# A change to a kernel

A Trainium2 kernel in raw Bass. Each change is traced through the code before it is run; then its result is given, and at the end why.

## The inputs

From the reference program:

~~~python
D_MODEL = 1024
BATCH = 1
SEQ = 256
DEPTH = 1
N_MEM = 256
EPS = 1e-6
FOX_HEADS = 8
FOX_HEAD_DIM = 64
FOX_WIDTH = FOX_HEADS * FOX_HEAD_DIM
Q_BLOCK = 128
GDN_HEADS = 4
GDN_HEAD_DIM = 128
GDN_WIDTH = GDN_HEADS * GDN_HEAD_DIM
CONV_WIDTH = 4
CHUNK = 64
MIX_WIDTH = FOX_WIDTH + GDN_WIDTH
IN_PROJ_SIZES = (FOX_WIDTH, FOX_WIDTH, FOX_WIDTH, FOX_HEADS,
                 GDN_WIDTH, GDN_WIDTH, GDN_WIDTH, GDN_WIDTH, GDN_HEADS, GDN_HEADS)
IN_PROJ_WIDTH = sum(IN_PROJ_SIZES)
SPLIT_POINTS = tuple(np.cumsum(IN_PROJ_SIZES)[:-1].tolist())
MEM_HEADS = 4
MEM_HEAD_DIM = D_MODEL // MEM_HEADS
D_FF = 2816
FFN_RESIDUAL_WEIGHT = 0.5
CONV_WIDTH_2 = D_MODEL
CONV_TAPS = 31
DIFF_HEADS = 8
DIFF_HEAD_DIM = 64
DIFF_V_DIM = 2 * DIFF_HEAD_DIM
QK_WIDTH = DIFF_HEADS * 2 * DIFF_HEAD_DIM
ATTN_WIDTH = DIFF_HEADS * DIFF_V_DIM
ROPE_THETA = 500000.0
ROPE_DIM = DIFF_HEAD_DIM // 4
IN_SIZES = (CONV_WIDTH_2, CONV_WIDTH_2, QK_WIDTH, QK_WIDTH, ATTN_WIDTH, D_MODEL, D_MODEL)
def setup_inputs(seed=0):
    out = dict(first_inputs(seed))
    for name, value in second_inputs(seed + 1).items():
        if name != "x":
            out[name + "_2"] = value
    return out
def setup_inputs(seed=0):
    import zlib
    import numpy as np
    out = dict(_drawn_inputs(seed))
    spreads = {}
    factors = {'ffn1_post_norm': 3.338,
     'gdn_out_norm': 3.304,
     'mix_post_norm': 2.901,
     'mem_pre_norm': 3.858,
     'mem_kv_norm': 2.733,
     'mem_post_norm': 3.343,
     'ffn2_pre_norm': 4.346,
     'ffn2_post_norm': 6.842,
     'norm1_g_2': 6.874,
     'conv_dw_b_2': 64.0,
     'conv_ln_g_2': 43.695,
     'conv_ln_b_2': 64.0,
     'b_pw2_2': 64.0,
     'q_norm_g_2': 8.0,
     'k_norm_g_2': 8.0,
     'lambda_q1_2': 64.0,
     'lambda_k1_2': 64.0,
     'lambda_q2_2': 8.0,
     'lambda_k2_2': 8.0,
     'subln_g_2': 39.775,
     'norm2_g_2': 6.784,
     'router_bias_2': 8.0}
    for name, (base, spread) in spreads.items():
        noise = np.random.default_rng([zlib.crc32(name.encode()), seed]).standard_normal(out[name].shape)
        drawn = base * np.exp(spread * noise) if base else spread * noise
        out[name] = __import__('jax').numpy.asarray(drawn.astype(out[name].dtype))
    for name, factor in factors.items():
        out[name] = (out[name] * factor).astype(out[name].dtype)
    return out
~~~

## The kernel

This version passes the check below. Parts that the changes do not touch are left out, as marked.

~~~python
from contextlib import ExitStack
import math
import numpy as np
import concourse.bass as bass
from concourse import mybir
F32 = mybir.dt.float32
F32R = mybir.dt.float32r
I32 = mybir.dt.int32
ALU = mybir.AluOpType
ACT = mybir.ActivationFunctionType
AX = mybir.AxisListType
P = 128
D = 1024
DC = D // P
S = 256
T = S // P
EPS = 1e-6
D_FF = 2816
FB = 256
NF = D_FF // FB
N_EXP = 64
NS = 4
SLOT = DC * 512 + 2 * D
LOADS = 3
PEEL = 2
STAGES = "ABCDEF"
NEG = -1e30
LEVELS = 6
ARENA = 16448
class Steps:
    def __init__(self, eng, own):
        self.eng, self.own, self.count = eng, own, {}
    def __call__(self, ins, sem=None):
        sem = self.own if sem is None else sem
        self.count[sem.name] = self.count.get(sem.name, 0) + 1
        ins.then_inc(sem, 1)
        self.eng.wait_ge(sem, self.count[sem.name])
class Queue:
    def __init__(self, eng, full, free):
        self.eng, self.full, self.free, self.n = eng, full, free, 0
    def fill(self):
        if self.n >= 8:
            self.eng.wait_ge(self.free, self.n - 7)
        self.n += 1
        return (self.n - 1) % 8
    def take(self):
        self.n += 1
        self.eng.wait_ge(self.full, self.n)
        return (self.n - 1) % 8
    def emptied(self):
        if self.n:
            self.eng.wait_ge(self.free, self.n)
# ... lines 53 to 65 left out
def program(nc, A, out, ctx):
    sems = {}
    def sem(name):
        if name not in sems:
            sems[name] = ctx.enter_context(nc.semaphore(name))
        return sems[name]
    def sb(name, shape, dt=F32):
        return ctx.enter_context(nc.sbuf_tensor(name, shape, dt))
    ring = [sb(f"ring{i}", [P, SLOT]) for i in range(NS)]
    wide = [r[:, 0:DC * 512].rearrange("p (c n) -> p c n", c=DC) for r in ring]
    down = [r[:, DC * 512:SLOT].rearrange("p (f n) -> p f n", f=2) for r in ring]
    h = sb("h", [P, T, D])
    xn = sb("xn", [P, T, D])
    xT = sb("xT", [P, DC, S])
    ident = sb("ident", [P, P])
    tri1 = sb("tri1", [P, 2 * P])
    tri, ones = tri1[:, 0:P], tri1[:, P:2 * P]
    tri_chunk = sb("tri_chunk", [P, P])
    ones_chunk = sb("ones_chunk", [P, P])
    causal = sb("causal", [P, P])
    causal_chunk = sb("causal_chunk", [P, P])
    levels = sb("levels", [P, LEVELS, P])
    earlier = sb("earlier", [P, 8, 8])
    eps = sb("eps", [P, 1])
    stat = sb("stat", [P, 32])
    sm = sb("sm", [P, 528])
    gainb = [sb(f"gainb{i}", [P, D]) for i in range(2)]
# ... lines 93 to 99 stand in the diff
        names = "abcd"[:len(shape)]
        if len(shape) > 1:
            v = v.rearrange(f"p ({' '.join(names)}) -> p {' '.join(names)}",
                            **{k: s for k, s in zip(names, shape)})
        return v
    def carve(start, *shape):
        end = start + int(np.prod(shape))
        assert end <= ARENA, (start, shape)
        return view(arena, start, shape), end
    def every(ap, *shape):
        for _ in shape:
            ap = ap.unsqueeze(1)
        return ap.to_broadcast([ap.shape[0], *shape, ap.shape[-1]])
    def along(ap, n):
        ap = ap.unsqueeze(len(ap.shape))
        return ap.to_broadcast([*ap.shape[:-1], n])
    psum_full, psum_free = sem("psum_full"), sem("psum_free")
    loaded = [sem(f"slot_loaded{i}") for i in range(NS)]
    v_step, a_step, g_step = sem("vector_step"), sem("scalar_step"), sem("gpsimd_step")
    x_loaded, params_loaded, consts = sem("x_loaded"), sem("params_loaded"), sem("consts_made")
    operands_set = sem("operands_set")
    scalar_in = sem("scalar_input_set")
    scalar_out = sem("scalar_output_set")
    gain_loaded = [sem(f"gain_loaded{i}") for i in range(2)]
    gain_used = sem("gain_used")
    out_done = sem("out_done")
    release = []
    handed = []
    passed = []
    class Pe:
# ... lines 130 to 132 left out
        def slot(self):
            b = self.block
            self.block += 1
            self.eng.wait_ge(loaded[b % NS], 16 * LOADS * (b // NS + 1))
            return b % NS
        def get(self):
            self.sets += 1
            self.eng.wait_ge(operands_set, self.sets)
        def released(self):
            release.append((psum_full, self.q.n))
    class Vec:
# ... lines 144 to 147 left out
        def feed(self):
            self.eng.sem_inc(operands_set, 1)
        def ask(self):
            self.eng.sem_inc(scalar_in, 1)
# ... lines 152 to 173 left out
    class Act:
# ... lines 175 to 177 left out
        def get(self):
            self.ins += 1
            self.eng.wait_ge(scalar_in, self.ins)
        def put(self):
            self.eng.sem_inc(scalar_out, 1)
        def take(self):
            b, full = passed[self.own]
            self.own += 1
            self.eng.wait_ge(psum_full, full)
            return b
        def taken(self):
            self.eng.wait_ge(psum_free, passed[self.own - 1][1])
        def bank(self):
# ... lines 191 to 216 left out
    def vec_residual(v, banks, weight):
# ... lines 218 to 222 left out
        for t in range(T):
            for n in range(2):
                at = slice(n * 512, (n + 1) * 512)
# ... lines 226 to 230 left out
    def vec_to_features(v, dst, chunks, gain=None, tell=True):
# ... lines 232 to 242 left out
    def pe_to_features(pe, src, chunks):
        for c in range(0, chunks, 2):
# ... lines 245 to 249 left out
            ins.then_inc(psum_full, 1)
# ... lines 251 to 253 left out
    def pe_tokens(pe, lhs, n=512, bias=None):
        w = wide[pe.slot()]
        for t in range(T):
# ... lines 257 to 262 left out
            ins.then_inc(psum_full, 1)
        pe.released()
    def pe_features(pe, rhs):
        w = wide[pe.slot()]
        for f in range(0, 4, 2):
# ... lines 268 to 273 left out
            ins.then_inc(psum_full, 1)
        pe.released()
    def pe_product(pe, lhs):
        for _ in range(2):
# ... lines 278 to 285 left out
    def weight(name):
        w = A[name]
        return w.rearrange("l d n -> (l d) n") if len(w.shape) == 3 else w
    def by_feature(name, lo, n=512, natural=False):
        how = "(c p) n -> p c n" if natural else "(p c) n -> p c n"
        return weight(name).rearrange(how, c=DC)[:, :, lo:lo + n]
    class Sp:
        def __init__(self, eng):
            self.eng, self.block = eng, 0
        def load(self, parts):
            b = self.block
            self.block += 1
            if b >= NS:
                self.eng.wait_ge(*release[b - NS])
            pairs = parts(b % NS)
            assert len(pairs) == LOADS
            for dst, src in pairs:
                self.eng.dma_start(dst, src).then_inc(loaded[b % NS], 16)
        def project(self, name, lo, n=512, natural=False):
            src = by_feature(name, lo, n, natural)
            self.load(lambda s: [(wide[s][:, a:b, 0:n], src[:, a:b, :])
                                 for a, b in ((0, 3), (3, 6), (6, 8))])
    ff_sg, ff_end = carve(0, 2, S)
    ff_tmp, ff_end = carve(ff_end, 2, S)
    gate_rows, ff_end = carve(ff_end, NS, S)
    addr = {t: nc.lookup_mloc(x).addr for t, x in (("arena", arena), ("xn", xn), ("xT", xT))}
    def parts_at(name, where, start, *shape):
        return nc.alloc_sbuf_tensor_at(name, [P, *shape], F32R, offset=addr[where] + 4 * start)
# ... lines 314 to 329 left out
    def ff_sems(tag):
        return [sem(f"{tag}_{x}") for x in ("gu_full", "silu_set", "hidden_set", "down_done")]
    def ff_weight_sems(tag):
        return [[sem(f"{tag}_{x}{p}") for p in range(3)] for x in ("high_set", "low_set")]
    def vec_cut_x(v):
        v.do(v.eng.tensor_copy(x_high[:], xT[:]))
        v.do(v.eng.tensor_tensor(x_low[:], xT[:], x_high[:].bitcast(F32), ALU.subtract))
        v.feed()
    def pe_ff(pe, tag, n):
        gu_full, _, hidden_set, down_done = ff_sems(tag)
        _, low_set = ff_weight_sems(tag)
        pe.get()
        pe.q.emptied()
        def second(a, j, first, last):
            b = a + NS * j
            pe.eng.wait_ge(hidden_set, 2 * b + 2)
            pe.eng.wait_ge(low_set[2], b + 1)
            for f in range(2):
                for t in range(T):
                    for i, (w, x) in enumerate(PAIRS):
                        for m in range(2):
                            ins = pe.eng.matmul(
                                ff_bank(t, m)[:], ff_h[x][:, a % 2, f, t * P:(t + 1) * P],
                                ff_w[2][w][:, f, m * 512:(m + 1) * 512],
                                start=first and f == 0 and i == 0,
                                stop=last and f == 1 and i == 2, skip_group_check=True)
            ins.then_inc(down_done, 1)
        for a, j in rounds(pe.eng, n, PEEL):
            b = a + NS * j
            if a >= PEEL:
                pe.eng.wait_ge(hidden_set, 2 * b - 2)
            for f in range(2):
                pe.eng.wait_ge(low_set[f], b + 1)
                bank = ps[4 + 2 * (a % 2) + f]
                for k in range(2):
                    for c in range(DC):
                        for i, (w, x) in enumerate(PAIRS):
                            ins = pe.eng.matmul(bank[:, k * S:(k + 1) * S],
                                                ff_w[f][w][:, c, k, :], (x_high, x_low)[x][:, c, :],
                                                start=c == 0 and i == 0,
                                                stop=c == DC - 1 and i == 2,
                                                skip_group_check=True)
                ins.then_inc(gu_full, 1)
            if a >= 1:
                second(a - 1, j, a == 1, False)
        second(n - 1, 0, False, True)
        release.extend((low_set[2], i + 1) for i in range(n))
        pe.block += n
    def act_ff(ac, tag, n, base):
        gu_full, silu_set, hidden_set, down_done = ff_sems(tag)
        high_set, _ = ff_weight_sems(tag)
        def cut(a, j, p):
            s = (base + a) % NS
            ac.eng.activation(ff_w[p][0][:], raw_piece(s, p), ACT.Copy).then_inc(high_set[p], 1)
        def arrived(a, j):
            ac.eng.wait_ge(loaded[(base + a) % NS], 16 * LOADS * ((base + a) // NS + 1 + j))
        ac.get()
        arrived(0, 0)
        cut(0, 0, 0)
        cut(0, 0, 1)
        for a, j in rounds(ac.eng, n, PEEL):
            b = a + NS * j
            more = a + 1 < n
            for f in range(2):
                ac.eng.wait_ge(gu_full, 2 * b + f + 1)
                if a >= 1:
                    ac.eng.wait_ge(hidden_set, 2 * b + f - 1)
                ac.eng.activation(ff_sg[:, f, :], ps[4 + 2 * (a % 2) + f][:, 0:S],
                                  ACT.Silu).then_inc(silu_set, 1)
                if more:
                    if f == 0:
                        arrived(a + 1, j)
                    cut(a + 1, j, f)
            if a >= 1:
                ac.eng.wait_ge(down_done, b)
            cut(a, j, 2)
    def vec_ff(v, tag, n, base, gate_loaded=None):
        _, silu_set, hidden_set, down_done = ff_sems(tag)
        high_set, low_set = ff_weight_sems(tag)
        hidden_step = sem(f"{tag}_hidden_step")
        v.ask()
        def cut(a, j, p):
            v.eng.wait_ge(high_set[p], a + NS * j + 1)
            v.eng.tensor_tensor(ff_w[p][1][:], raw_piece((base + a) % NS, p),
                                ff_w[p][0][:].bitcast(F32), ALU.subtract).then_inc(low_set[p], 1)
# ... lines 415 to 446 left out
        base = []
# ... lines 448 to 480 left out
    STAGE_PARTS = {"A": dense("ffn1", 0), "D": dense("ffn2", 4)}
    FH, FD = 8, 64
    GH, GD, CH = 4, 128, 64
# ... lines 484 to 504 left out
        softT, _ = carve(0, 3 * FH, P)
# ... lines 506 to 945 left out
    def memory():
        MH, HC = 4, 2
# ... lines 948 to 1040 left out
            def take(dst, n):
                for c in range(0, DC, 2):
                    b = v.q.take()
                    do(e.tensor_copy(dst[:, c:c + 2, :], view(ps[b], 0, (2, S))), psum_free)
# ... lines 1045 to 1104 left out
    BIAS0 = ARENA - D
    bias_rows, _ = carve(BIAS0, D)
    bias_loaded = sem("bias_rows_loaded")
# ... lines 1108 to 1111 left out
    def pe_mod(pe, which, parts, halves=(0, 1)):
# ... lines 1113 to 1129 left out
    def vec_mod_parts(v, parts, halves=(0, 1)):
# ... lines 1131 to 1163 left out
    def hybrid():
        TAPS, MAPS, HD, HEADS = 31, 16, 64, 8
# ... lines 1166 to 1214 left out
        def pool_part(eng, g, gains_before):
# ... lines 1216 to 1218 left out
            eng.dma_start(bias_rows[0:6], A["b_ada_2"].rearrange("l (j n) -> (l j) n", j=6))\
               .then_inc(bias_loaded, 16)
            eng.dma_start(bias_rows[6:7], A["b_pw2_2"]).then_inc(bias_loaded, 16)
# ... lines 1222 to 1224 left out
        def pe_part(pe):
            mm, tr = pe.eng.matmul, pe.eng.transpose
            pe.get()
            pe.eng.wait_ge(bias_loaded, 32)
# ... lines 1229 to 1237 left out
            ins.then_inc(psum_full, 1)
# ... lines 1239 to 1246 left out
            for t in range(T):
                for c in range(0, DC, 4):
# ... lines 1249 to 1252 left out
                    ins.then_inc(psum_full, 1)
# ... lines 1254 to 1263 left out
            for t in range(T):
                kw = (t + 1) * P
                for maps in bank_heads(t, MAPS):
# ... lines 1267 to 1272 left out
                    ins.then_inc(psum_full, 1)
            for t in range(T):
                pe.get()
                blocks = [(hd, k) for hd in range(HEADS) for k in range(t + 1)]
                for i in range(0, len(blocks), 4):
# ... lines 1278 to 1281 left out
                    ins.then_inc(psum_full, 1)
                pe.get()
                for h0 in range(0, HEADS, 4):
# ... lines 1285 to 1290 left out
                    ins.then_inc(psum_full, 1)
# ... lines 1292 to 1296 left out
        def vec_part(v):
            e, do = v.eng, v.do
            tt, ts, cp, stt = e.tensor_tensor, e.tensor_scalar, e.tensor_copy, \
# ... lines 1300 to 1314 left out
            left = 2 * math.pi
            for bits in (2.0 ** -5, 2.0 ** -15, None):
                part = float(np.float32(left)) if bits is None else round(left / bits) * bits
# ... lines 1318 to 1347 left out
            for n, (i, c) in enumerate(steps):
                src = u[:, c, i:i + S]
# ... lines 1350 to 1360 left out
            for i in range(2):
                at = slice(i * T, (i + 1) * T)
# ... lines 1363 to 1461 left out
        def act_part(a):
# ... lines 1463 to 1474 left out
            for i in range(3):
                for n in range(2):
                    for t in range(T):
                        b = a.take()
                        dst = qk[:, i * T + t, n * 8:(n + 1) * 8, :] if i < 2 else \
                            val[:, t, n * 512:(n + 1) * 512]
                        src = view(ps[b], 0, (8, HD)) if i < 2 else ps[b][:]
                        f(dst, src, ACT.Copy).then_inc(psum_free, 1)
# ... lines 1483 to 1495 left out
            for c in range(0, DC, 2):
                bank = a.bank()
# ... lines 1498 to 1514 left out
        def gate_to_dram(a, i):
            for n in range(2):
                for t in range(T):
                    b = a.take()
                    a.eng.activation(gate_stages[i][:, t, n * 512:(n + 1) * 512], ps[b][:],
                                     ACT.Sigmoid).then_inc(psum_free, 1)
# ... lines 1521 to 1523 left out
        def sp_part(sp):
            sp_mod(sp, SCALE1)
            sp_mod(sp, SHIFT1)
            for lo in range(0, 7 * D, 512):
                sp.project("w_in_2", lo)
            for lo in (0, 512):
                sp.project("w_pw2_2", lo, natural=True)
            sp_mod(sp, GATE1)
            for lo in (0, 512):
                sp.project("w_out_2", lo)
        return (pe_part, vec_part, act_part, sp_part), pool_part
    if "E" in STAGES:
# ... lines 1536 to 1542 stand in the diff
        gates, e = carve(e, T, N_EXP)
        scores, e = carve(e, T, N_EXP)
        choice, e = carve(e, T, N_EXP)
# ... lines 1546 to 1562 stand in the diff
            if load_bias:
                g(eng.memset(bias_rows, 0.0))
                eng.dma_start(bias_rows[0:6], A["b_ada_2"].rearrange("l (j n) -> (l j) n", j=6))\
                   .then_inc(bias_loaded, 16)
                eng.dma_start(bias_rows[6:7], A["b_pw2_2"]).then_inc(bias_loaded, 16)
            eng.dma_start(router, weight("w_router_2").rearrange("(p c) n -> p c n", c=DC))\
# ... lines 1569 to 1612 stand in the diff
                v.answer()
            v.feed()
            vec_norm(v, h)
            g = v.gain()
            vec_mod_parts(v, parts_F)
            for n in range(2):
                at = slice(n * 512, (n + 1) * 512)
                b = v.q.take()
                do(e.scalar_tensor_tensor(scale2[:, at], ps[b][:], 1.0, g[:, at],
                                          ALU.add, ALU.mult), psum_free)
            vec_mod(v, shift2, parts_F)
# ... lines 1624 to 1639 stand in the diff
                    do(e.max(best[:, t, g_, :], choice[:, t, g_ * PER:(g_ + 1) * PER]))
            do(tt(gsum, best[:, :, :, 0], best[:, :, :, 1], ALU.add))
            for t in range(T):
                mine, other = along(gsum[:, t], GROUPS), every(gsum[:, t], GROUPS)
                do(tt(more[:, t], other, mine, ALU.is_equal))
                do(tt(more[:, t], more[:, t], earlier[:], ALU.mult))
                do(tt(left[:, t].rearrange("p (a b) -> p a b", a=GROUPS), other, mine, ALU.is_gt))
                do(tt(more[:, t], more[:, t],
                      left[:, t].rearrange("p (a b) -> p a b", a=GROUPS), ALU.add))
            do(e.tensor_reduce(rank, more, AX.X, ALU.add))
            do(ts(rank, rank, TOP_GROUPS - 0.5, NEG, ALU.is_gt, ALU.mult))
            for t in range(T):
                by_group = choice[:, t].rearrange("p (g e) -> p g e", g=GROUPS)
# ... lines 1653 to 1719 stand in the diff
    def _(eng):
        pe = Pe(eng)
        eng.wait_ge(consts, 1)
        for i, (pe_part, _, _, _) in enumerate(stages):
            if i == min(1, len(stages) - 1):
                eng.wait_ge(consts, 2)
                eng.wait_ge(params_loaded, 16 * (len(params) - PRE_GAINS))
            pe_part(pe)
    @block.vector
    def _(eng):
        v = Vec(eng)
# ... lines 1731 to 1733 left out
        for i, (_, vec_part, _, _) in enumerate(stages):
# ... lines 1735 to 1740 left out
    def _(eng):
        a = Act(eng)
        for i, (dst, src) in enumerate(params):
# ... lines 1744 to 1746 left out
        for i, (_, _, act_part, _) in enumerate(stages):
# ... lines 1748 to 1755 left out
    def _(eng):
        g = Steps(eng, g_step)
        def select(ap, pattern, base, mult, op, fill):
            g(eng.affine_select(out=ap, in_=ap, pattern=pattern, compare_op=op, fill=fill,
                                base=base, channel_multiplier=mult))
        half = slice(0, P // 2)
# ... lines 1762 to 1777 left out
        g(eng.memset(causal[:], 0.0))
        select(causal[:], [[-1, P]], 0, 1, ALU.is_ge, NEG)
        g(eng.memset(causal_chunk[:], 0.0))
        select(causal_chunk[:], [[1, P]], 0, -1, ALU.is_ge, NEG)
        g(eng.memset(causal_chunk[half, rest], NEG))
        g(eng.memset(earlier[:], 1.0))
        select(earlier[:], [[1, 8], [-1, 8]], 0, 0, ALU.is_gt, 0.0)
        g(eng.memset(levels[:], 0.0))
        for k in range(LEVELS):
            w = 1 << k
            part = levels[:, k, :].rearrange("p (i c) -> p i c", c=2 * w)[:, :, w:2 * w]
# ... lines 1789 to 1794 stand in the diff
                eng.wait_ge(gain_used, k - 1)
            eng.dma_start(gainb[k % 2][:], A[name][0].partition_broadcast(P))\
               .then_inc(gain_loaded[k % 2], 16)
        if "E" in STAGES:
            pool_E(eng, g, gain_order.index("norm1_g_2"))
        if "F" in STAGES:
            pool_F(eng, g, "E" not in STAGES)
    @block.sync
    def _(eng):
        sp = Sp(eng)
        eng.dma_start(h[:], A["x"].rearrange("b (t p) d -> p (b t) d", p=P)).then_inc(x_loaded, 16)
        for _, _, _, sp_part in stages:
# ... lines 1807 to 1820 left out
~~~

## The check

Each version is built for the chip and then run in the instruction-level simulator with its race detector on. The run must end, and the outputs must be finite and agree with the reference within bounds. A version can fail by a data race, a semaphore race, a deadlock, NaN or inf, wrong values, a read of memory that it has not written, or a refusal by the build. The simulator fills memory that was never written with NaN and refuses most reads of bytes that still belong to an earlier tile.

## Change 1, to the kernel above

~~~diff
--- before.py
+++ after.py
@@ -93,7 +93,6 @@
     preg = sb("preg", [P, 5, DC])
     arena = sb("arena", [P, ARENA])
     ps = [ctx.enter_context(nc.psum_tensor(f"bank{i}", [P, 512], F32)) for i in range(8)]
-    gates_dram = nc.dram_tensor("gates_by_expert", [N_EXP, S], F32).ap()
     hybrid_gates = nc.dram_tensor("hybrid_gates", [2, P, T, D], F32).ap()
     def view(t, start, shape):
         v = t[:, start:start + int(np.prod(shape))]
@@ -1536,7 +1535,50 @@
         STAGE_PARTS["E"], pool_E = hybrid()
     def experts():
         GROUPS, PER, TOP_GROUPS, SCALE = 8, 8, 4, 2.5
-        router, e = carve(ff_end, DC, N_EXP)
+        SEATS, OVER, PAIRED = 64, 32, 2
+        COLS = N_EXP + OVER
+        NPAIR = COLS // 2
+        NQUAD = COLS // 4
+        AHEAD = 2
+        LATE = [(13 * x) % OVER for x in range(OVER)]
+        quads, one, two = [], 0, 0
+        for q in range(NQUAD):
+            late = 0 if q < AHEAD else \
+                (q - AHEAD + 1) * OVER // (NQUAD - AHEAD) - (q - AHEAD) * OVER // (NQUAD - AHEAD)
+            first = slice(0, 4, 2) if late == 2 else slice(0, 4 - late)
+            after = slice(1, 4, 2) if late == 2 else slice(4 - late, 4)
+            quads.append((one, 4 - late, first, N_EXP + two, late, after))
+            one, two = one + 4 - late, two + late
+        assert (one, two) == (N_EXP, OVER)
+        column = [0] * COLS
+        for q, (c0, n0, at0, c1, n1, at1) in enumerate(quads):
+            for c, n, at in ((c0, n0, at0), (c1, n1, at1)):
+                for k, m in enumerate(range(4)[at][:n]):
+                    column[4 * q + m] = c + k
+        def rounded(name, start, *shape):
+            n = int(np.prod(shape))
+            assert start + n <= ARENA
+            return parts_at(name, "arena", start, *shape), start + n
+        e = 0
+        tok_high, e = rounded("tokens_high", e, T, DC, P)
+        tok_low, e = rounded("tokens_low", e, T, DC, P)
+        picks, seated, y_high = [None] * 2, [None] * 2, None
+        for i in range(2):
+            picks[i], e = rounded(f"picks{i}", e, T, 4, SEATS)
+            seated[i], e = rounded(f"seated{i}", e, S)
+        y_high, e = rounded("y_high", e, 2, 512)
+        y_low, e = rounded("y_low", e, 2, 512)
+        sg, e = carve(e, 256)
+        hid, e = carve(e, 256)
+        hidT, e = carve(e, 2, P)
+        turn, e = carve(e, T, COLS)
+        seat, e = carve(e, T, COLS, 2)
+        count1, e = carve(e, P)
+        token1, e = carve(e, S)
+        own, e = carve(e, 2, 2)
+        sh_sg, e = carve(e, 2, S)
+        sh_hid, e = carve(e, 2, S)
+        router, e = carve(e, DC, N_EXP)
         gate2 = gainb[(len(gain_order)) % 2][:]
         scale2, e = carve(e, D)
         shift2, e = carve(e, D)
@@ -1546,17 +1588,41 @@
         left, e = carve(e, T, N_EXP)
         best, e = carve(e, T, GROUPS, 8)
         more, e = carve(e, T, GROUPS, GROUPS)
-        gatesT, e = carve(e, S)
         bias64, e = carve(e, N_EXP)
         parts_F, e = carve(e, 2, 512)
         assert e <= BIAS0
+        turnT = view(arena, BIAS0, (S,))
+        gatesT = view(arena, BIAS0 + S, (S,))
+        late_of = view(arena, BIAS0 + 2 * S, (OVER,))
+        before = view(arena, BIAS0 + 2 * S + OVER, (OVER,))
+        late_turn = view(arena, BIAS0 + 2 * S + 2 * OVER, (OVER,))
         gsum, rank, total = view(sm, 0, (T, GROUPS)), view(sm, 16, (T, GROUPS)), \
             view(sm, 32, (T,))
-        router_loaded, gates_stored = sem("router_loaded"), sem("gates_stored")
-        gate_loaded = [sem(f"gate_row_loaded{i}") for i in range(NS)]
-        hidden_set = ff_sems("moe")[2]
-        NB = N_EXP + 1
+        many, blocks, upto, since = (view(sm, 40 + 2 * i, (2,)) for i in range(4))
+        late_rows = view(sm, 48, (OVER,))
+        late_no = sb("late_block_numbers", [P, OVER])
+        live = sb("block_has_tokens", [1, COLS], I32)
+        late_expert = sb("late_block_expert", [1, OVER], I32)
+        packed = [x[:].rearrange("p a b -> p (a b)").rearrange("p (c n) -> p c n", c=DC)
+                  for x in (xn, xT)]
+        router_loaded = sem("router_loaded")
+        tokens_high_set, tokens_low_set = sem("tokens_high_set"), sem("tokens_low_set")
+        shared_full, shared_silu = sem("shared_gu_full"), sem("shared_silu_set")
+        shared_hid, shared_done = sem("shared_hidden_set"), sem("shared_down_done")
+        mask_set, rank_full = sem("expert_mask_set"), sem("expert_rank_full")
+        tables_set, tables_full = sem("late_tables_set"), sem("late_tables_full")
+        late_full, late_set, live_set = sem("late_full"), sem("late_set"), sem("live_set")
+        picks_set, pick_full, packed_set = sem("picks_set"), sem("pick_full"), sem("packed_set")
+        own_full, own_set, seated_set = sem("own_full"), sem("own_set"), sem("seated_set")
+        gu_full, silu_set, hid_set = sem("pair_gu_full"), sem("pair_silu_set"), sem("pair_hid_set")
+        hidT_full, hidT_set = sem("pair_hidT_full"), sem("pair_hidT_set")
+        y_full, y_high_set, y_low_set = sem("pair_y_full"), sem("y_high_set"), sem("y_low_set")
+        routed_done = sem("routed_done")
+        gu_in = [sem(f"expert_gu_in{i}") for i in range(NS)]
+        down_in = [sem(f"expert_down_in{i}") for i in range(NS)]
         base = []
+        def slot_of(k):
+            return (base[0] + 1 + k) % NS
         def pool_part(eng, g, load_bias):
             if not load_bias:
                 eng.wait_ge(arena_free, 1)
@@ -1569,44 +1635,159 @@
                .then_inc(router_loaded, 16)
             eng.dma_start(bias64, A["router_bias_2"][0].partition_broadcast(P))\
                .then_inc(router_loaded, 16)
-            eng.wait_ge(gates_stored, 16)
-            def gate_row(x, slot):
-                eng.dma_start(gate_rows[:, slot, :].unsqueeze(1),
-                              gates_dram[bass.ds(x, 1), :].partition_broadcast(P))\
-                   .then_inc(gate_loaded[slot], 16)
-            for x in range(NS):
-                gate_row(x, x)
-            with eng.Fori(0, N_EXP // NS - 1) as j:
-                for i in range(NS):
-                    eng.wait_ge(hidden_set, 2 * (NS * j + i + 1) + 2)
-                    gate_row(NS * j + NS + i, i)
         def pe_part(pe):
-            mm, tr = pe.eng.matmul, pe.eng.transpose
-            pe.get()
-            pe.eng.wait_ge(bias_loaded, 32)
+            mm, tr, wait = pe.eng.matmul, pe.eng.transpose, pe.eng.wait_ge
+            pe.get()
+            wait(bias_loaded, 32)
             pe_mod(pe, SCALE2, parts_F)
             pe_mod(pe, SHIFT2, parts_F)
             pe_mod(pe, GATE2, parts_F, (0,))
             pe.get()
             pe_to_features(pe, strided(xn), DC)
             pe.get()
-            pe.eng.wait_ge(router_loaded, 32)
+            wait(router_loaded, 32)
             b = pe.q.fill()
             for t in range(T):
                 for c in range(DC):
                     ins = mm(ps[b][:, t * N_EXP:(t + 1) * N_EXP], xT[:, c, t * P:(t + 1) * P],
                              router[:, c, :], start=c == 0, stop=c == DC - 1)
+            mm(ps[b][:, 128:256], ones, tri, start=True, stop=True)
+            ins = mm(ps[b][:, 256:258], tri, ones[:, 0:2], start=True, stop=True)
             ins.then_inc(psum_full, 1)
             pe_mod(pe, GATE2, parts_F, (1,))
-            pe.get()
-            b = pe.q.fill()
-            for t in range(T):
-                ins = tr(ps[b][0:N_EXP, t * P:(t + 1) * P], gates[:, t, :], ident[:])
-            ins.then_inc(psum_full, 1)
+            pe.q.emptied()
             base.append(pe.block)
-            pe_ff(pe, "moe", NB)
+            s = pe.slot()
+            for f in range(2):
+                for k in range(2):
+                    for c in range(DC):
+                        at = slice((2 * k + f) * P, (2 * k + f + 1) * P)
+                        ins = mm(ps[4 + f][:, k * S:(k + 1) * S], wide[s][:, c, at], xT[:, c, :],
+                                 start=c == 0, stop=c == DC - 1)
+                ins.then_inc(shared_full, 1)
+            def shared_down(t):
+                for f in range(2):
+                    for n in range(2):
+                        ins = mm(ps[2 * t + n][:], sh_hid[:, f, t * P:(t + 1) * P],
+                                 down[s][:, f, n * 512:(n + 1) * 512], start=f == 0, stop=False,
+                                 skip_group_check=True)
+                return ins
+            def pick(q, k):
+                bank = ps[6 + k % 2]
+                for n in range(2):
+                    c = 2 * k + n
+                    for t in range(T):
+                        for x, part in enumerate((tok_high, tok_low)):
+                            ins = mm(bank[:, n * 256:(n + 1) * 256], part[:, t, c, :],
+                                     picks[q % 2][:, t].rearrange("p m s -> p (m s)"),
+                                     start=t == 0 and x == 0, stop=t == T - 1 and x == 1)
+                ins.then_inc(pick_full, 1)
+            def owners(i):
+                for t in range(T):
+                    for g in range(2):
+                        r = slice(SEATS * g, SEATS * (g + 1))
+                        m = 2 * (i % 2) + g
+                        ins = mm(ps[5 - i % 2][r, 256:258],
+                                 picks[i // 2 % 2][:, t, m, :].bitcast(F32),
+                                 seat[:, t, column[2 * i + g], :], start=t == 0, stop=t == T - 1)
+                ins.then_inc(own_full, 1)
+            def scatter(i):
+                wait(y_low_set, 2 * (i + 1))
+                wait(seated_set, i + 1)
+                for t in range(T):
+                    for n in range(2):
+                        for part in (y_high, y_low):
+                            ins = mm(ps[2 * t + n][:], seated[i % 2][:, t * P:(t + 1) * P],
+                                     part[:, n, :], start=False,
+                                     stop=i == NPAIR - 1 and part is y_low, skip_group_check=True)
+                return ins
+            wait(mask_set, 1)
+            mm(ps[7][:, 0:64], tri, left[:, 0], start=True, stop=True)
+            mm(ps[7][:, 64:128], tri, left[:, 1], start=True, stop=False)
+            mm(ps[7][:, 64:128], ones, left[:, 0], start=False, stop=True)
+            for t in range(T):
+                mm(ps[7][:, 128:192], ones, left[:, t], start=t == 0, stop=t == T - 1)
+            for t in range(T):
+                ins = mm(ps[7][0:N_EXP, 192:194], left[:, t], ones[:, 0:2], start=t == 0,
+                         stop=t == T - 1)
+            ins.then_inc(rank_full, 1)
+            wait(shared_hid, 2)
+            shared_down(0)
+            wait(tables_set, 1)
+            mm(ps[7][0:N_EXP, 200:202], tri[0:N_EXP, 0:N_EXP], blocks[0:N_EXP], start=True,
+               stop=True)
+            for t in range(T):
+                tr(ps[6][0:N_EXP, t * P:(t + 1) * P], turn[:, t, 0:N_EXP], ident[:])
+                ins = tr(ps[6][0:N_EXP, S + t * P:S + (t + 1) * P], gates[:, t, :], ident[:])
+            ins.then_inc(tables_full, 1)
+            shared_down(1).then_inc(shared_done, 1)
+            release.append((shared_done, 1))
+            pe.block += COLS
+            wait(tables_set, 2)
+            few = slice(0, N_EXP)
+            for t in range(T):
+                at = slice(256 + t * OVER, 256 + (t + 1) * OVER)
+                mm(ps[7][:, at], turnT[few, t * P:(t + 1) * P], late_of[few], start=True, stop=False)
+                mm(ps[7][:, at], ones[few], late_turn[few], start=False, stop=True)
+                at = slice(320 + t * OVER, 320 + (t + 1) * OVER)
+                mm(ps[7][:, at], gatesT[few, t * P:(t + 1) * P], late_of[few], start=True, stop=True)
+            mm(ps[7][0:32, 384:384 + OVER], token1[few, 0:1].to_broadcast([N_EXP, 32]), late_of[few],
+               start=True, stop=True).then_inc(late_full, 1)
+            wait(tokens_high_set, 1)
+            wait(tokens_low_set, 1)
+            wait(picks_set, 1)
+            owners(0)
+            for k in range(4):
+                if k % 2:
+                    wait(late_set, 1)
+                if k >= 2:
+                    wait(packed_set, k - 1)
+                pick(0, k)
+            for i in range(NPAIR):
+                q, half = i // 2, i % 2
+                slots = [slot_of(2 * i + g) for g in range(2)]
+                use = [(2 * i + g) // NS + 1 for g in range(2)]
+                for g in range(2):
+                    wait(gu_in[slots[g]], 32 * use[g])
+                wait(packed_set, 4 * (q + 1))
+                wait(own_set, i)
+                for c in range(DC):
+                    for g in range(2):
+                        at = half * P + g * SEATS
+                        ins = mm(ps[4 + half][SEATS * g:SEATS * (g + 1), :],
+                                 packed[q % 2][:, c, at:at + SEATS], wide[slots[g]][:, c, :],
+                                 start=c == 0, stop=c == DC - 1, skip_group_check=True)
+                ins.then_inc(gu_full, 1)
+                if i:
+                    scatter(i - 1)
+                if q + 1 < NQUAD:
+                    wait(picks_set, q + 2)
+                    pick(q + 1, 2 * half)
+                wait(hid_set, i + 1)
+                for j in range(2):
+                    ins = tr(ps[4 + half][:, j * P:(j + 1) * P], hid[:, j * P:(j + 1) * P],
+                             ident[:])
+                ins.then_inc(hidT_full, 1)
+                if i + 1 < NPAIR:
+                    owners(i + 1)
+                if q + 1 < NQUAD:
+                    pick(q + 1, 2 * half + 1)
+                for g in range(2):
+                    wait(down_in[slots[g]], 16 * use[g])
+                wait(hidT_set, i + 1)
+                for n in range(2):
+                    if q + 1 < NQUAD:
+                        wait(packed_set, 4 * (q + 1) + 2 * half + n + 1)
+                    for j in range(2):
+                        for g in range(2):
+                            r = slice(SEATS * g, SEATS * (g + 1))
+                            ins = mm(ps[6 + n][r, :], hidT[:, j, r],
+                                     down[slots[g]][:, j, n * 512:(n + 1) * 512],
+                                     start=j == 0, stop=j == 1, skip_group_check=True)
+                    ins.then_inc(y_full, 1)
+            scatter(NPAIR - 1).then_inc(routed_done, 1)
         def vec_part(v):
-            e, do = v.eng, v.do
+            e, do, wait = v.eng, v.do, v.eng.wait_ge
             tt, ts, cp = e.tensor_tensor, e.tensor_scalar, e.tensor_copy
             if "E" not in STAGES:
                 v.ask()
@@ -1624,16 +1805,25 @@
             for t in range(T):
                 do(tt(xn[:, t], xn[:, t], scale2, ALU.mult))
                 do(tt(xn[:, t], xn[:, t], shift2, ALU.add))
+            v.ask()
             vec_mod_parts(v, parts_F, (0,))
             b = v.q.take()
             do(cp(gate2[:, 0:512], ps[b][:]), psum_free)
             v.feed()
             vec_to_features(v, xT, DC)
+            wait(tokens_high_set, 1)
+            do(tt(tok_low[:], xn[:].rearrange("p t (q c) -> p t c q", c=DC),
+                  tok_high[:].bitcast(F32), ALU.subtract), tokens_low_set)
             b = v.q.take()
-            do(cp(left, view(ps[b], 0, (T, N_EXP))), psum_free)
+            do(cp(left, view(ps[b], 0, (T, N_EXP))))
+            do(cp(count1, ps[b][:, 128:256]))
+            do(cp(seat[:, 0, :, 0], ps[b][:, 256:257].to_broadcast([P, COLS])), psum_free)
             v.ask()
+            do(cp(token1[:, 0:P], count1))
+            do(ts(token1[:, P:S], count1, float(P), None, ALU.add))
+            do(ts(seat[:, 1, :, 0], seat[:, 0, :, 0], float(P), None, ALU.add))
             v.answer()
-            e.wait_ge(router_loaded, 32)
+            wait(router_loaded, 32)
             do(tt(choice, scores, every(bias64, T), ALU.add))
             for t in range(T):
                 for g_ in range(GROUPS):
@@ -1653,67 +1843,163 @@
                 do(tt(by_group, by_group, along(rank[:, t], PER), ALU.add))
                 do(e.max(best[:, t, 0, :], choice[:, t]))
                 do(e.match_replace(left[:, t], best[:, t, 0, :], choice[:, t], 2 * NEG))
-            do(tt(left, left, choice, ALU.not_equal))
+            do(tt(left, left, choice, ALU.not_equal), mask_set)
             do(tt(gates, scores, left, ALU.mult))
             do(e.tensor_reduce(total, gates, AX.X, ALU.add))
             do(e.reciprocal(total, total))
             do(ts(total, total, SCALE, None, ALU.mult))
             do(tt(gates, gates, along(total, N_EXP), ALU.mult))
+            do(cp(seat[:, :, 0:N_EXP, 1], gates))
             vec_mod_parts(v, parts_F, (1,))
             b = v.q.take()
             do(cp(gate2[:, 512:D], ps[b][:]), psum_free)
-            v.feed()
-            b = v.q.take()
-            do(cp(gatesT[0:N_EXP], ps[b][0:N_EXP, 0:S]), psum_free)
-            v.ask()
-            vec_cut_x(v)
-            e.wait_ge(gates_stored, 16)
-            vec_ff(v, "moe", NB, base[0], gate_loaded)
+            for f in range(2):
+                wait(shared_silu, f + 1)
+                do(tt(sh_hid[:, f], sh_sg[:, f], ps[4 + f][:, S:2 * S], ALU.mult), shared_hid)
+            def choose(q):
+                c0, n0, at0, c1, n1, at1 = quads[q]
+                for t in range(T):
+                    for c, n, at in ((c0, n0, at0), (c1, n1, at1)):
+                        if n:
+                            last = t == T - 1 and (c == c1 or not n1)
+                            do(tt(picks[q % 2][:, t, at, :], every(count1[:, 0:SEATS], n),
+                                  along(turn[:, t, c:c + n], SEATS), ALU.is_equal),
+                               picks_set if last else None)
+            def seats(i):
+                wait(own_full, i + 1)
+                do(cp(own[:, i % 2], ps[5 - i % 2][:, 256:258]), own_set)
+                do(ts(seated[i % 2][:], token1, own[:, i % 2, 0:1], None, ALU.is_equal),
+                   seated_set)
+            wait(rank_full, 1)
+            do(tt(turn[:, :, 0:N_EXP], view(ps[7], 0, (T, N_EXP)), left, ALU.mult))
+            do(ts(live[:, 0:N_EXP], ps[7][0:1, 128:192], 0.5, None, ALU.is_gt), live_set)
+            few = slice(0, N_EXP)
+            do(cp(many[few], ps[7][few, 192:194]))
+            do(ts(blocks[few], many[few], SEATS + 0.5, None, ALU.is_gt))
+            for k in (2, 3):
+                do(e.scalar_tensor_tensor(blocks[few], many[few], k * SEATS + 0.5, blocks[few],
+                                          ALU.is_gt, ALU.add), tables_set if k == 3 else None)
+            choose(0)
+            wait(tables_full, 1)
+            do(cp(upto[few], ps[7][few, 200:202]))
+            do(tt(since[few], upto[few], blocks[few], ALU.subtract))
+            do(ts(late_of[few], late_no[few], upto[few, 0:1], None, ALU.is_lt))
+            do(ts(before[few], late_no[few], since[few, 0:1], None, ALU.is_lt))
+            do(tt(late_of[few], late_of[few], before[few], ALU.subtract))
+            do(ts(late_turn[few], late_no[few], since[few, 0:1], 1.0, ALU.subtract, ALU.add))
+            do(ts(late_turn[few], late_turn[few], -float(SEATS), None, ALU.mult))
+            do(tt(late_turn[few], late_turn[few], late_of[few], ALU.mult))
+            do(cp(turnT[few], ps[6][few, 0:S]))
+            do(cp(gatesT[few], ps[6][few, S:2 * S]), tables_set)
+            choose(1)
+            wait(late_full, 1)
+            do(cp(turn[:, :, N_EXP:COLS], view(ps[7], 256, (T, OVER))))
+            do(cp(seat[:, :, N_EXP:COLS, 1], view(ps[7], 320, (T, OVER))))
+            do(cp(late_rows[0:1], ps[7][0:1, 384:384 + OVER]))
+            do(ts(live[:, N_EXP:COLS], late_rows[0:1], 0.5, None, ALU.is_gt))
+            do(ts(late_expert[:], late_rows[0:1], -1.0, 0.0, ALU.add, ALU.max), late_set)
+            seats(0)
+            for i in range(NPAIR):
+                half = i % 2
+                wait(silu_set, i + 1)
+                do(e.scalar_tensor_tensor(hid, ps[4 + half][:, 256:512], own[:, half, 1:2], sg,
+                                          ALU.mult, ALU.mult), hid_set)
+                wait(hidT_full, i + 1)
+                do(cp(hidT, view(ps[4 + half], 0, (2, P))), hidT_set)
+                if i + 1 < NPAIR:
+                    seats(i + 1)
+                if half and i // 2 + 2 < NQUAD:
+                    choose(i // 2 + 2)
+                for n in range(2):
+                    wait(y_high_set, 2 * i + n + 1)
+                    do(tt(y_low[:, n, :], ps[6 + n][:], y_high[:, n, :].bitcast(F32),
+                          ALU.subtract), y_low_set)
+            wait(routed_done, 1)
             vec_gated_product(v, ff_bank, gate2)
         def act_part(a):
+            f, do, wait = a.eng.activation, a.do, a.eng.wait_ge
             if "E" not in STAGES:
                 a.get()
                 a.do(a.eng.activation(cT[:], cT[:], ACT.Silu))
                 a.put()
             act_norm(a, h)
             a.get()
-            a.do(a.eng.activation(scores, left, ACT.Sigmoid))
+            do(f(tok_high[:], xn[:].rearrange("p t (q c) -> p t c q", c=DC), ACT.Copy),
+               tokens_high_set)
+            a.get()
+            do(f(scores, left, ACT.Sigmoid))
             a.put()
-            a.get()
-            a.eng.dma_start(gates_dram, gatesT[0:N_EXP]).then_inc(gates_stored, 16)
-            a.eng.wait_ge(gates_stored, 16)
-            act_ff(a, "moe", NB, base[0])
+            for k in range(2):
+                wait(shared_full, k + 1)
+                do(f(sh_sg[:, k], ps[4 + k][:, 0:S], ACT.Silu), shared_silu)
+            def pack(n):
+                q, k = n // 4, n % 4
+                wait(pick_full, n + 1)
+                do(f(packed[q % 2][:, 2 * k:2 * k + 2, :], view(ps[6 + k % 2], 0, (2, 256)),
+                     ACT.Copy), packed_set)
+            for k in range(4):
+                pack(k)
+            for i in range(NPAIR):
+                half = i % 2
+                wait(gu_full, i + 1)
+                do(f(sg, ps[4 + half][:, 0:256], ACT.Silu), silu_set)
+                if i // 2 + 1 < NQUAD:
+                    for k in range(2):
+                        pack(4 * (i // 2 + 1) + 2 * half + k)
+                for n in range(2):
+                    wait(y_full, 2 * i + n + 1)
+                    do(f(y_high[:, n, :], ps[6 + n][:], ACT.Copy), y_high_set)
         def sp_part(sp):
             sp_mod(sp, SCALE2)
             sp_mod(sp, SHIFT2)
             sp_mod(sp, GATE2)
+            wait = sp.eng.wait_ge
             gu = A["w_exp_gu_2"].rearrange("l e (p c) n -> (l e) p c n", c=DC)
             dn = A["w_exp_down_2"].rearrange("l e (f p) n -> (l e) p f n", p=P)
-            def parts(x):
-                return lambda s: [
-                    (wide[s][:, 0:4, :].unsqueeze(1),
-                     gu[bass.ds(x, 1), :, 0:4, :].rearrange("e p c n -> p e c n")),
-                    (wide[s][:, 4:8, :].unsqueeze(1),
-                     gu[bass.ds(x, 1), :, 4:8, :].rearrange("e p c n -> p e c n")),
-                    (down[s].unsqueeze(1), dn[bass.ds(x, 1)].rearrange("e p f n -> p e f n"))]
-            sg = weight("w_sh_gu_2").rearrange("(p c) n -> p c n", c=DC)
+            sg_ = weight("w_sh_gu_2").rearrange("(p c) n -> p c n", c=DC)
             sd = weight("w_sh_down_2").rearrange("(f p) n -> p f n", p=P)
-            sp.load(lambda s: [(wide[s][:, 0:4, :], sg[:, 0:4, :]),
-                               (wide[s][:, 4:8, :], sg[:, 4:8, :]), (down[s], sd)])
-            for b in range(1, NS):
-                sp.load(parts(b - 1))
-            low_set = ff_weight_sems("moe")[1]
-            with sp.eng.Fori(0, N_EXP // NS - 1) as j:
-                for i in range(NS):
-                    sp.eng.wait_ge(low_set[2], NS * j + i + 1)
-                    s = (base[0] + i) % NS
-                    for dst, src in parts(NS * j + NS + i - 1)(s):
-                        sp.eng.dma_start(dst, src).then_inc(loaded[s], 16)
-            sp.block += N_EXP - NS
-            sp.load(parts(N_EXP - 1))
-        return (pe_part, vec_part, act_part, sp_part), pool_part
+            sp.load(lambda s: [(wide[s][:, 0:4, :], sg_[:, 0:4, :]),
+                               (wide[s][:, 4:8, :], sg_[:, 4:8, :]), (down[s], sd)])
+            def expert(c):
+                if c < N_EXP:
+                    return c
+                x = c - N_EXP
+                return sp.eng.value_load(late_expert[0:1, x:x + 1], min_val=0, max_val=N_EXP - 1)
+            for i in range(NPAIR):
+                here = [(k, column[k], slot_of(k)) for k in (2 * i, 2 * i + 1)]
+                if i == AHEAD:
+                    wait(live_set, 1)
+                if i == 2 * AHEAD:
+                    wait(late_set, 1)
+                if i < AHEAD:
+                    for k, c, s in here:
+                        wait(*release[base[0] + 1 + k - NS])
+                        for a in (0, 4):
+                            sp.eng.dma_start(wide[s][:, a:a + 4, :], gu[c][:, a:a + 4, :])\
+                              .then_inc(gu_in[s], 16)
+                        sp.eng.dma_start(down[s], dn[c]).then_inc(down_in[s], 16)
+                    continue
+                which = [(expert(c), sp.eng.value_load(live[0:1, c:c + 1], min_val=0, max_val=1))
+                         for _, c, _ in here]
+                wait(gu_full, i - 1)
+                for (k, c, s), (x, some) in zip(here, which):
+                    for a in (0, 4):
+                        sp.eng.dma_start(wide[s][:, a:a + 4, :].unsqueeze(1),
+                                         gu[bass.ds(x, 1), :, a:a + 4, :].rearrange(
+                                             "e p c n -> p e c n"), cond=some)\
+                          .then_inc(gu_in[s], 16)
+                wait(y_full, 2 * (i - 1))
+                for (k, c, s), (x, some) in zip(here, which):
+                    sp.eng.dma_start(down[s].unsqueeze(1),
+                                     dn[bass.ds(x, 1)].rearrange("e p f n -> p e f n"),
+                                     cond=some).then_inc(down_in[s], 16)
+            sp.block += COLS
+        def late_numbers(eng, g):
+            for x, number in enumerate(LATE):
+                g(eng.memset(late_no[:, x:x + 1], float(number)))
+        return (pe_part, vec_part, act_part, sp_part), pool_part, late_numbers
     if "F" in STAGES:
-        STAGE_PARTS["F"], pool_F = experts()
+        STAGE_PARTS["F"], pool_F, late_numbers = experts()
     stages = [STAGE_PARTS[x] for x in STAGES]
     block = ctx.enter_context(nc.Block())
     @block.tensor
@@ -1789,6 +2075,8 @@
             g(eng.memset(part, 1.0))
             select(part, [[-2 * w, P // (2 * w)], [0, w]], 0, 1, ALU.is_ge, 0.0)
             select(part, [[2 * w, P // (2 * w)], [0, w]], w, -1, ALU.is_gt, 0.0)
+        if "F" in STAGES:
+            late_numbers(eng, g)
         eng.sem_inc(consts, 1)
         for k, name in enumerate(gain_order):
             if k >= 2:
~~~

### Trace

1. Hunks in order.
- Scratch: `gates_dram` is dropped.
- `experts()` head: the arena is recarved from 0 for `tok_high/low`, `picks`, `seated`, `y_high/low`, `hid`, `turn`, `seat`, `count1`, `token1`, `own`. `COLS` = 96, `NPAIR` = 48, `NQUAD` = 24, with the `LATE` order. `turnT`, `gatesT`, `late_of`, `before`, `late_turn` sit at `BIAS0`. New tensors are `late_no`, `live`, `late_expert`; about 25 semaphores are new.
- Pool: the gate row DMAs go; `late_numbers` memsets are added before `consts`.
- PE: ranks, tables, picks, owners, per-pair matmuls and scatter replace `pe_ff`; banks 0-3 accumulate, 4/5 hold gate/up, hidT and owners, 6/7 picks and y.
- Vec: `seat`, `count1`, `token1`, masks, late tables, `choose`, `seats`, `hid`, `y_low`.
- Act: `tok_high`, shared silu, `pack`, `y_high`.
- Sp: 96 columns over 4 slots, conditional loads, register experts.

2. Arena space and lifetimes. The tok parts take 4096 floats, picks and seated 2*(512+256) = 1536, y 2048, sg/hid/hidT 768, turn 192, seat 384, count1 128, token1 256, own 4, shared 1024: 10436. Router adds 512, scale2 and shift2 2048, parts_F 1024, and the small tables fit under `assert e <= BIAS0` (15424). The area at `BIAS0` held `bias_rows`. Its last reader is the `GATE2` half-1 mod on PE. `turnT` is written after `tables_full`, which PE raises later in its order, so that reuse closes.

3. Is every column's capacity enough? `turn` holds an inclusive rank times the mask, and `picks` compares it with `count1[:, 0:64]`. An expert with n tokens needs extra blocks at n > 64, 128 and 192, as `blocks` counts for k = 1, 2, 3. The total assignments are 256*8 = 2048, so the extra blocks are at most 32 = `OVER`. This holds.

4. What are `count1` and `token1`? `mm(ps[b][:, 128:256], ones, tri)` computes ones.T @ tri. Element [m, n] is the sum over k of tri[k, n], the same for every partition m. It varies along the free axis: 1, 2, ..., 128 if `tri` is an inclusive triangle. `mm(ps[b][:, 256:258], tri, ones[:, 0:2])` gives tri.T @ ones, which varies by partition: m + 1. The first goes to `count1` and `token1[:, 0:P]`, the second to `seat[:, 0, :, 0]`. The uses agree: `seated` compares `token1` along the free axis with a per-row token number in `own`.

5. Late tables. `upto` = tri.T @ blocks is the prefix over experts and `since` = upto - blocks. `late_of[e, x]` is (no < upto) - (no < since), so 1 exactly where block x belongs to expert e. Example: expert 5 has 70 tokens and is the first overflow, so since = 0, upto = 1 and late_of[5, x with number 0] = 1. `late_turn` = -64*(no - since + 1) = -64, and 66 + (-64) = 2, so rank 66 sits at seat 2. Tokens outside the expert get turn 0 - 64, which is not in 1..64. These two matmuls are right.

6. Which expert number goes to the loads? `mm(ps[7][0:32, 384:384 + OVER], token1[few, 0:1].to_broadcast([N_EXP, 32]), late_of[few])` yields, for block x, the sum over e of token1[e, 0]*late_of[e, x]. By step 4, token1[e, 0] is column 0 of ones.T @ tri: one constant for all e, namely 1. For expert 5 the result is 1, not 6. Then `late_rows` = 1, `live` = 1, and `ts(late_expert[:], late_rows[0:1], -1.0, 0.0, ALU.add, ALU.max)` gives 0. The -1 with the max at 0 only makes sense if the row holds expert + 1, which is the partition-varying value in `seat[:, 0, :, 0]`.

7. Does anything restore the number? `expert(c)` loads `late_expert[0:1, x:x+1]` directly and `gu[bass.ds(x, 1), ...]` uses it. Every live late column therefore gets expert 0's weights, while `picks`, gates and owners carry the tokens of the real expert. The results are finite and wrong for tokens beyond 64 of any expert other than 0. It shows only if some expert has more than 64 of 256 tokens. The mean is 32, selection is by group, and `router_bias_2` is scaled by 8, so an overloaded expert is likely; the router's draws are not printed.

8. Conditional loads. For k < 4 all slots are filled unconditionally, so a skipped load leaves finite old weights. Such a column has no picked tokens, hence zero rows. PE waits `32 * use` on `gu_in`, so a skipped DMA must still raise the semaphore; the Trainium skill does not say. Columns of pairs 2 and 3 are normal experts (late = 0 for q < 2) and follow `live_set`; pair 4 follows `late_set`. In order.

9. Slot reuse at pair i. Pair i-2 used the same slots. `wait(gu_full, i - 1)` means gate/up matmuls of pair i-2 are complete, and `wait(y_full, 2 * (i - 1))` covers its down matmuls. At i = 2 these are 1 and 2; at i = 47, 46 and 92. Closed.

10. Banks 6/7. At i = 0, pick(1,0) writes bank 6 after packed_set 4; y n=0 waits 5 and n=1 waits 6. At i = 1, scatter(0) waits y_low 2 before the next pick. The last quad has no picks, and scatter still separates the y writes. pick(0,1) on bank 7 waits `late_set`. Orderly.

11. Banks 4/5. At i = 0, hidT goes to bank 4, `hidT_full` is raised, then `owners(1)` writes `ps[5 - 1]` = bank 4, columns 256:258. Vec may at that time be reading columns 0:256 by `cp(hidT, view(ps[4 + half], 0, (2, P)))`; `wait(hidT_set, i + 1)` comes only later on PE. The bytes are disjoint, but the PSUM page of the Trainium skill says a TensorE write and a VectorE read in one bank and quadrant collide even on disjoint columns. This repeats for every i < 47. It is a real hazard on the chip; whether the simulator's detector reports disjoint bytes by timing or at all is not printed.

12. xn and xT reuse. packed[0] writes follow pick(0,k), which waits both token parts; packed[1] writes follow PE's router and shared reads. Shared work waits `mask_set` and `shared_hid` 2 before bank 7 and the down matmuls. The `ps[5]` owners(0) write follows `shared_hid`.

13. Weighing. Two faults stand: late columns load expert 0 (steps 6-7), which is wrong arithmetic on every schedule once an expert overflows, and a possible same-bank overlap of owners with the hidT copy (step 11), which depends on timing and on the detector's granularity. The first is expected to decide: finite outputs off the reference, with the bank conflict as the alternative.

Verdict before the run: it gives wrong values (chance of passing: 14 in 100).

### Result

The version failed with a data race.

~~~text
PsumBankConflict: PSUM bank conflict (core 0): DVE READ(bank4) and the earlier PE WRITE(bank4) both use PSUM bank 4, partitions 0-31, and nothing orders them: the earlier instruction is PE instruction #4417 and engine DVE is only synchronized with PE instructions through #4414.
Prior Instruction I-4110 :  PE Matmult out=[dt.float32@bank4_set+256:[[512, 64], [1, 2]]] in=[dt.float32@arena_set+8836:[[16448, 128], [1, 2]], dt.float32@picks0_61_set+384:[[512, 128], [1, 64]]] start_tensor_calc=False stop_tensor_calc=True tile_size=(128, 64) tile_position=(0, 0) 
Current Instruction I-9875 : DVE TensorCopy wait:S[pair_hidT_full]>=1 out=[dt.float32@arena_set+8192:[[16448, 128], [1, 256]]] in=[dt.float32@bank4_set:[[512, 128], [1, 256]]]  update:S[pair_hidT_set]++1
~~~

## Trying a fix

Step 11 names it: PE #4417 is `owners(1)`, t 1, g 0, on bank 4; `pair_hidT_full` covers PE only through #4414 while DVE copies `hidT`. The repair orders `owners` behind `hidT_set`. Step 6's wrong expert number is mended too, with `seat`'s partition-varying numbers.

~~~diff
--- before.py
+++ after.py
@@ -1732,5 +1732,5 @@
                 at = slice(320 + t * OVER, 320 + (t + 1) * OVER)
                 mm(ps[7][:, at], gatesT[few, t * P:(t + 1) * P], late_of[few], start=True, stop=True)
-            mm(ps[7][0:32, 384:384 + OVER], token1[few, 0:1].to_broadcast([N_EXP, 32]), late_of[few],
+            mm(ps[7][0:32, 384:384 + OVER], seat[few, 0, 0, 0:1].to_broadcast([N_EXP, 32]), late_of[few],
                start=True, stop=True).then_inc(late_full, 1)
             wait(tokens_high_set, 1)
@@ -1769,6 +1769,4 @@
                              ident[:])
                 ins.then_inc(hidT_full, 1)
-                if i + 1 < NPAIR:
-                    owners(i + 1)
                 if q + 1 < NQUAD:
                     pick(q + 1, 2 * half + 1)
@@ -1776,4 +1774,6 @@
                     wait(down_in[slots[g]], 16 * use[g])
                 wait(hidT_set, i + 1)
+                if i + 1 < NPAIR:
+                    owners(i + 1)
                 for n in range(2):
                     if q + 1 < NQUAD:
~~~

The copy of `hidT` now ends before `owners` writes its bank, and it needs nothing from `owners`, so no wait cycle forms; `seats` still gets `own_full` before `choose` reuses `picks`. No space or count changes. `seat[e, 0, 0, 0]` is e + 1 and is set before `tables_set`. The remaining risks are the semaphores of skipped conditional loads and another conflict that the first stop hid. Chance of passing: 77 in 100.

The patched version passed the check.

The run confirms that `owners` behind `wait(hidT_set, i + 1)` clears the conflict; the patched version was not run on a chip. The order cures the fault. It gives up the overlap of the `owners` matmuls with the `hidT` copy, and also puts them behind `down_in`; `wait(hidT_set, i + 1)` directly before `owners` at its old place would avoid the latter. The expert-number hunk was not tested alone, so it is not proven.

## Why change 1 failed

The deciding rule is the PSUM page's, in the Trainium skill: a TensorE write and a VectorE read must not meet in one bank and quadrant, even on disjoint columns. By that page an overlap on a chip raises `PSUM_COLLISION` and mostly spoils the read; with owners directly behind the transposes, overlap is likely (not run).

Before the change, `pe_ff` waited for `hidden_set` to reach `2 * b - 2` before it rewrote a gate/up bank.

The trace in hindsight. Step 11 found the exact pair but left open whether the detector would report it; step 13 called it something that "depends on timing and on the detector's granularity" and ranked it below the wrong values. Two things were allowed for without checking: that an unordered pair might be reported only if the accesses overlap in time, and that disjoint bytes might excuse it. The printed code already showed no wait between `hidT_full` and `owners(i + 1)` on PE, so no ordering exists on any schedule. The check runs with a race detector and lists a data race as a failure, and bank and quadrant, not bytes, are the unit to guard. The race also falls at `i` = 0, whereas wrong values are compared only after the run ends, and by step 7 need an expert with more than 64 tokens.

Steps 6 and 7 are right in arithmetic. The patched version reads `seat[few, 0, 0, 0:1]` in place of the constant, so it does not have this fault. What that fault alone would produce was not run. Step 1's "about 25 semaphores" is too low: the diff adds 28 single semaphores and two groups of four, 36 in all. Nothing in the result turns on that count.

To carry over. When a change packs small matmul outputs into spare columns of a PSUM bank, check by bank and quadrant which other engine may still be reading or writing there, for both parities of the rotation. Rank such a pair, when no chain of waits orders it, above a value error that only the final comparison can show.
